# A change to a kernel

A Trainium2 kernel in raw Bass. Each change is traced through the code before it is run; then its result is given, and at the end why.

## The inputs

From the reference program:

~~~python
D_MODEL = 2048
BATCH = 1
SEQ = 256
DEPTH = 1
MLA_HEADS = 8
MLA_Q_RANK = 768
MLA_KV_RANK = 512
MLA_NOPE = 128
MLA_ROPE = 64
MLA_V = 128
ROPE_THETA = 10000.0
Q_BLOCK = 128
NSA_HEADS = 8
NSA_GROUPS = 2
NSA_HPG = NSA_HEADS // NSA_GROUPS
NSA_DK = 192
NSA_DV = 128
CMP_LEN = 32
CMP_STRIDE = 16
CMP_HIDDEN = 256
SLC_LEN = 64
SLC_TOPN = 16
WINDOW = 512
N_BRANCH = 3
NSA_Q_BLOCK = 64
REL_BUCKETS = 32
REL_MAX_DIST = 128
D_FF = 5632
EPS = 1e-6
MIX_WIDTH = MLA_HEADS * MLA_V + NSA_HEADS * NSA_DV
IN_SPLITS = (
    MLA_Q_RANK,
    MLA_KV_RANK,
    MLA_ROPE,
    NSA_HEADS * NSA_DK,
    N_BRANCH * NSA_GROUPS * NSA_DK,
    N_BRANCH * NSA_GROUPS * NSA_DV,
    NSA_HEADS * N_BRANCH,
)
D_IN = sum(IN_SPLITS)
kernel_name = 'hybrid_mla_nsa_macaron_adaln'
_drawn_inputs = setup_inputs
def setup_inputs(seed: int = 0) -> dict:
    key = jax.random.key(seed)
    keys = iter(jax.random.split(key, 40))
    L, D = DEPTH, D_MODEL
    def nrm(shape, s=1.0):
        return jax.random.normal(next(keys), shape, jnp.float32) * s
    def w(shape, fan_in, s=1.0):
        return nrm(shape, s * fan_in ** -0.5)
    def gain(shape):
        return 1.0 + nrm(shape, 0.02)
    return {
        'x': nrm((BATCH, SEQ, D)),
        'c': nrm((BATCH, D)),
        'w_ada': w((L, D, 9 * D), D, 0.5),
        'b_ada': nrm((L, 9 * D), 0.02),
        'norm_ffn1': gain((L, D)),
        'w1_gate': w((L, D, D_FF), D),
        'w1_up': w((L, D, D_FF), D),
        'w1_down': w((L, D_FF, D), D_FF),
        'norm_mix': gain((L, D)),
        'w_in': w((L, D, D_IN), D),
        'mla_q_norm': gain((L, MLA_Q_RANK)),
        'w_uq': w((L, MLA_Q_RANK, MLA_HEADS * (MLA_NOPE + MLA_ROPE)), MLA_Q_RANK),
        'mla_kv_norm': gain((L, MLA_KV_RANK)),
        'w_ukv': w((L, MLA_KV_RANK, MLA_HEADS * (MLA_NOPE + MLA_V)), MLA_KV_RANK),
        'pe_cmp_k': nrm((L, CMP_LEN, NSA_DK), 0.1),
        'w_cmp_k1': w((L, CMP_LEN * NSA_DK, CMP_HIDDEN), CMP_LEN * NSA_DK),
        'w_cmp_k2': w((L, CMP_HIDDEN, NSA_DK), CMP_HIDDEN),
        'pe_cmp_v': nrm((L, CMP_LEN, NSA_DV), 0.1),
        'w_cmp_v1': w((L, CMP_LEN * NSA_DV, CMP_HIDDEN), CMP_LEN * NSA_DV),
        'w_cmp_v2': w((L, CMP_HIDDEN, NSA_DV), CMP_HIDDEN),
        'rel_bias': nrm((REL_BUCKETS, NSA_HEADS), 0.1),
        'w_out': w((L, MIX_WIDTH, D), MIX_WIDTH),
        'norm_ffn2': gain((L, D)),
        'w2_gate': w((L, D, D_FF), D),
        'w2_up': w((L, D, D_FF), D),
        'w2_down': w((L, D_FF, D), D_FF),
        'norm_final': gain((D,)),
    }
def setup_inputs(seed=0):
    import zlib
    import numpy as np
    out = dict(_drawn_inputs(seed))
    spreads = {}
    factors = {'b_ada': 3.779,
     'norm_ffn1': 8.0,
     'norm_mix': 8.0,
     'mla_q_norm': 8.0,
     'mla_kv_norm': 8.0,
     'pe_cmp_k': 8.0,
     'w_cmp_k1': 3.644,
     'w_cmp_k2': 3.633,
     'pe_cmp_v': 40.092,
     'rel_bias': 24.502,
     'norm_ffn2': 23.001,
     'norm_final': 8.504}
    for name, (base, spread) in spreads.items():
        noise = np.random.default_rng([zlib.crc32(name.encode()), seed]).standard_normal(out[name].shape)
        drawn = base * np.exp(spread * noise) if base else spread * noise
        out[name] = __import__('jax').numpy.asarray(drawn.astype(out[name].dtype))
    for name, factor in factors.items():
        out[name] = (out[name] * factor).astype(out[name].dtype)
    return out
~~~

## The kernel

This version passes the check below. Parts that the changes do not touch are left out, as marked.

~~~python
from contextlib import ExitStack
import numpy as np
import concourse.bass as bass
from concourse import mybir
P = 128
F32 = mybir.dt.float32
F32R = mybir.dt.float32r
ALU = mybir.AluOpType
ACT = mybir.ActivationFunctionType
AX = mybir.AxisListType
D, SEQ, FF = 2048, 256, 5632
TT = SEQ // P
KD = D // P
KF = FF // P
CW = 512
Q_RANK, KV_RANK, ROPE, NOPE, VD = 768, 512, 64, 128, 128
HEADS = 8
DK = NOPE + ROPE
GROUPS, HPG = 2, 4
CMP_LEN, CMP_STRIDE, CMP_HID = 32, 16, 256
N_CMP = (SEQ - CMP_LEN) // CMP_STRIDE + 1
# ... lines 22 to 26 left out
C_Q, C_KV, C_KR = 0, Q_RANK, Q_RANK + KV_RANK
C_NQ = C_KR + ROPE
# ... lines 29 to 33 left out
RING = 4
ADA_CHUNKS = 9 * D // CW
START_CHUNKS = 8
START_STEPS = KD // 2 + 1
CMP_PANELS = 24
STAGES = {"gu0": (FF // CW, KD), "dn0": (D // CW, KF // 2), "win": (D_IN // CW + 1, KD // 2),
          "uq": (HEADS * DK // CW, Q_RANK // P // 2), "ukv": (HEADS * 2 * P // CW, KV_RANK // P // 2),
          "wout": (D // CW, KD // 2), "gu1": (FF // CW, KD), "dn1": (D // CW, KF // 2)}
def slot_of(stage, j, last):
    if stage in ("uq", "ukv"):
        return min(range(RING), key=lambda s: last[s])
    panels = STAGES[stage][1]
# ... lines 46 to 49 left out
def count_panels():
    table, uses, last, n = {}, [0] * RING, [None] * RING, 0
    for stage, (units, panels) in STAGES.items():
        for u in range(units):
            for j in range(panels):
                s = slot_of(stage, j, last)
                uses[s] += 1
                table[stage, u, j] = (n, uses[s], last[s], s)
# ... lines 58 to 67 stand in the diff
        of[stage, u] = [(q + e, a) for e, a in enumerate(accs)]
        q += len(accs)
    assert q == ADA_CHUNKS
# ... lines 71 to 77 stand in the diff
            step += START_STEPS if stage == "start" else KD
    steps[ADA_CHUNKS] = step
    return of, before, steps
PANELS = count_panels()
ADA_OF, ADA_BEFORE, ADA_STEPS = count_chunks()
LATE = ADA_OF["late", 0][0][0]
class Unit:
    def __init__(self, stage, first, i=None, step=1, times=1):
        self.stage, self.first, self.i, self.step, self.times = stage, first, i, step, times
    def at(self, f):
        v = [f(self.first + r * self.step) for r in range(self.times)]
        if self.i is None or self.times == 1:
            return v[0]
        by = v[1] - v[0]
        assert all(b - a == by for a, b in zip(v, v[1:])), (self.stage, v)
        return self.i * by + v[0]
# ... lines 94 to 103 left out
def units(eng, stage, first, last, step=1):
    times = (last - first) // step
    assert times * step == last - first
    with eng.Fori(0, times) as i:
        for e in range(step):
            yield Unit(stage, first + e, i, step, times)
def before(U):
    return Unit(U.stage, U.first - 1, U.i, U.step, U.times)
# ... lines 112 to 133 left out
def decoder_layer(nc, x, c, w_ada, b_ada, norm_ffn1, w1_gate, w1_up, w1_down, norm_mix, w_in,
# ... lines 135 to 140 left out
    bias_scratch = nc.dram_tensor("bias_by_distance", (HEADS + 1, P, 384), F32, kind="Internal")
# ... lines 142 to 147 left out
    w_ada_t = tiles(w_ada[0])
    x_t = x[0].rearrange("(t p) n -> p t n", p=P)
    out_t = out[0].rearrange("(t p) n -> p t n", p=P)
    with ExitStack() as ctx:
        def sb(name, shape, dt=F32, within=ctx):
            return within.enter_context(nc.sbuf_tensor(name, shape, dt))
# ... lines 154 to 156 left out
        ones = sb("ones", [P, P])
# ... lines 158 to 161 left out
        ada_raw = sb("ada_raw", [P, RING, 2 * CW])
        mod_cols = sb("mod_cols", [P, 9 * KD])
        VROWS = {"ffn1": 0, "mix": 16, "ffn2": 32, "q": 48, "kv": 54, "c": 58}
        NV = 58 + KD
        v_cols = sb("v_cols", [P, NV])
        silu_c = sb("silu_c", [P, KD])
        scale_cols = sb("scale_cols", [P, KD])
        stat = sb("stat", [P, 6, 4])
        norm_tmp = sb("norm_tmp", [P, 2, CW])
        with ExitStack() as s:
            acc = sb("ada_acc", [P, 2, CW], within=s)
# ... lines 173 to 180 stand in the diff
        with ExitStack() as s:
            probs = sb("probs", [P, 2, 3 * P], within=s)
        sg_hold = sb("sg_hold", [P, TT, CW])
        with ExitStack() as s:
            hT_hi = sb("hT_hi", [P, KD, SEQ], F32R, within=s)
            hT_lo = sb("hT_lo", [P, KD, SEQ], F32R, within=s)
        with ExitStack() as s:
# ... lines 188 to 194 stand in the diff
            rope_sb = sb("rope_sb", [P, TT, 2, ROPE // 2], within=s)
            row_max = sb("row_max", [P, 24, 2], within=s)
            neg_max = sb("neg_max", [P, 24, 2], within=s)
# ... lines 198 to 202 left out
        with ExitStack() as s:
# ... lines 204 to 206 left out
            rev_sb = sb("rev_sb", [HEADS + 1, 384], within=s)
# ... lines 208 to 238 left out
        NSA = 2 * HEADS
        ps = ctx.enter_context(nc.psum_tensor("ps", [P, 8, CW], F32))
        T_BANK, ADA_BANK, MISC_BANK = 4, 6, 7
        raw_landed = [sem(f"raw_landed{s}") for s in range(RING)]
        hi_done, lo_done, mm_done = sem("hi_done"), sem("lo_done"), sem("mm_done")
        ada_landed = [sem(f"ada_landed{s}") for s in range(RING)]
        b_landed = [sem(f"b_landed{s}") for s in range(2)]
        acc_step = sem("acc_step")
        acc_turned, mod_done = sem("acc_turned"), sem("mod_done")
        const_landed, x_landed, rel_landed = sem("const_landed"), sem("x_landed"), sem("rel_landed")
        rel_set = sem("rel_set")
        ones_set, rows_set = sem("ones_set"), sem("rows_set")
        v_turned, v_done, silu_c_done = sem("v_turned"), sem("v_done"), sem("silu_c_done")
        rev_mm, rev_done, rev_stored = sem("rev_mm"), sem("rev_done"), sem("rev_stored")
        dve_step, pool_step = sem("dve_step"), sem("pool_step")
        gu = [{n: sem(f"{n}{f}") for n in ("silu_done", "prod_done", "prod_turned", "actT_hi_done",
                                          "actT_lo_done")} for f in range(2)]
        nrm = {n: {m: sem(f"{m}_{n}") for m in ("squares", "mean", "root", "xn_done", "turned", "tmp_done",
# ... lines 257 to 259 left out
        res = {n: {m: sem(f"{m}_{n}") for m in ("bank_read", "x_added")} for n in ("dn0", "wout", "dn1")}
        copied = {n: sem(f"copied_{n}") for n in ("win", "uq", "ukv")}
# ... lines 262 to 267 left out
                                 "gates_done", "cmp_scored", "cmp_ready", "cmp_exped",
                                 "cmp_turned", "cmp_copied", "cmp_pv", "cmp_o", "cmp_w_landed",
                                 "rope_landed")}
# ... lines 271 to 277 stand in the diff
        def ada_steps(U, e, n):
            return U.at(lambda u: ADA_STEPS[ADA_OF[U.stage, u][e][0]] + n)
        block = ctx.enter_context(nc.Block())
        @block.sync
        def _(sp):
            def load(U, j, src, width=CW):
                free = U.slot_free(j)
                if free is not None:
                    sp.wait_ge(lo_done, free)
                dst = raw[:, U.slot(j), :].rearrange("p (k n) -> p k n", k=2)[:, :, 0:width]
                sp.dma_start(dst, src).then_inc(raw_landed[U.slot(j)], 16)
# ... lines 289 to 321 stand in the diff
                    p = j - ada_after.get(U.stage, 0)
                    if 0 <= p < 8 * len(chunks):
                        load_ada(U, p // 8, p % 8)
                    panel(U, j)
            def gate_up(f):
                def panel(U, j):
                    load(U, j, columns((gate_w, up_w)[j % 2][f], j // 2 * 2, U))
                return panel
# ... lines 330 to 352 stand in the diff
            for U in units(sp, "dn0", 1, STAGES["dn0"][0]):
                load_unit(U, rows_of(down_w[0]))
            load_unit(Unit("win", 0), rows_of(w_in_t))
            for U in units(sp, "win", 1, STAGES["win"][0] - 1, 2):
                load_unit(U, rows_of(w_in_t))
            load_unit(Unit("win", STAGES["win"][0] - 1), rows_of(w_in_t, LAST_W))
            sp.wait_ge(copied["win"], 1)
            sp.dma_start(w2k[:, :, :], tiles(w_cmp_k2[0])).then_inc(A["cmp_w_landed"], 16)
            sp.dma_start(w2v[:, :, :], tiles(w_cmp_v2[0])).then_inc(A["cmp_w_landed"], 16)
# ... lines 362 to 367 left out
            for m in range(CMP_PANELS):
                l0 = m % 8 * 4
                if m < RING:
                    sp.wait_ge(acc_step, ADA_STEPS[LATE])
                else:
                    sp.wait_ge(A["cw_used"], m - RING + 1)
                rows, src = [(P, k1[0:P]), (ROPE, k1[P:DK]), (P, v1)][m // 8]
                sp.dma_start(ada_raw[0:rows, m % RING, :].rearrange("p (l n) -> p l n", l=4),
                             src[:, l0:l0 + 4, :]).then_inc(ada_landed[m % RING], 16)
                if m == RING:
                    sp.wait_ge(mm_done, Unit("win", STAGES["win"][0] - 1).done(KD // 2 - 1))
                    sp.dma_start(rope_sb[:, :, :, :], rope_c).then_inc(A["rope_landed"], 16)
                    sp.wait_ge(rev_stored, 16)
# ... lines 381 to 394 stand in the diff
            for a, b in ((1, 5), (5, STAGES["gu1"][0])):
                for U in units(sp, "gu1", a, b):
                    load_unit(U, gate_up(1))
            load_unit(Unit("dn1", 0), rows_of(down_w[1]))
            sp.wait_ge(gat[2]["gate_b_done"], 4)
# ... lines 400 to 403 left out
            for t in range(TT):
                for h in range(2):
                    sp.wait_ge(final_done, 2 * t + h + 1)
# ... lines 407 to 410 left out
        def _(pool):
# ... lines 412 to 451 left out
        def _(pe):
# ... lines 453 to 456 left out
            def panel(U, j, T, k, bank, first, last, width=CW, tile_ready=None):
                pe.wait_ge(lo_done, U.done(j))
                s = U.slot(j)
                for t in range(TT):
                    if tile_ready is not None:
                        tile_ready(t)
                    for kk in range(2):
                        mm = three(ps[:, bank + t, 0:width], T[0][:, k + kk, t * P:(t + 1) * P],
                                   T[1][:, k + kk, t * P:(t + 1) * P],
                                   w_hi[:, s, kk * CW:kk * CW + width], w_lo[:, s, kk * CW:kk * CW + width],
                                   first and kk == 0, last and kk == 1)
                mm.then_inc(mm_done, 1)
            def turn_ada(U, e):
                q = U.at(lambda u: ADA_OF[U.stage, u][e][0])
                a = ADA_OF[U.stage, U.first][e][1]
                pe.wait_ge(acc_step, ada_steps(U, e, START_STEPS if U.stage == "start" else KD))
                if not (U.stage == "start" and U.first == 0):
                    pe.wait_ge(mod_done, q)
# ... lines 475 to 492 stand in the diff
                    pe.wait_ge(nrm[n]["T_lo_done" if n == "o" else "tmp_done"], r - nb + 1)
                for kk in range(2):
                    for t in range(TT):
                        dst = ps[:, T_BANK + r % nb, (kk * TT + t) * P:(kk * TT + t + 1) * P]
                        if src is None:
                            k = 2 * r + kk
                            mm = pe.matmul(dst, x_sb[:, t, k * P:(k + 1) * P], diag_r[:, t, :], start=True, stop=True)
                        else:
                            mm = pe.transpose(dst, src(2 * r + kk, t), ident[:, :])
                mm.then_inc(nrm[n]["turned"], 1)
# ... lines 503 to 506 left out
            def turn_products(f, U):
                pe.wait_ge(gu[f]["prod_done"], U.at(lambda u: 2 * u + 2))
                for b in range(2):
                    for kk in range(2):
                        for t in range(TT):
                            mm = pe.transpose(ps[:, T_BANK + b, (kk * TT + t) * P:(kk * TT + t + 1) * P],
                                              act_sg[:, t, (2 * b + kk) * P:(2 * b + kk + 1) * P], ident[:, :])
                    mm.then_inc(gu[f]["prod_turned"], 1)
            def gate_up_unit(f, U, fresh):
                prev = None if U.first == 0 else before(U)
                for j in range(KD):
                    if fresh:
                        r = j // 2
                        if j % 2 == 0:
                            rounds_ahead(NORM_OF[U.stage], r)
                            pe.wait_ge(nrm[NORM_OF[U.stage]]["T_lo_done"], r + 1)
                    elif j == 0:
                        pe.wait_ge(gu[f]["silu_done"], U.at(lambda u: 2 * u))
                    elif j == 1:
                        pe.wait_ge(gu[f]["prod_done"], U.at(lambda u: 2 * u))
                    panel(U, j, (hT_hi, hT_lo), j // 2 * 2, 2 * (j % 2), j < 2, j >= KD - 2)
                    if j == 13 and (U.stage, U.first) in ADA_OF:
                        turn_ada(U, 0)
                    if not fresh and j == 1:
                        turn_products(f, prev)
# ... lines 532 to 557 left out
            pe.transpose(ps[:, MISC_BANK, 0:NV], v_rows[:, :], ident[0:NV, 0:NV]).then_inc(v_turned, 1)
            pe.wait_ge(rel_landed, 16)
            pe.wait_ge(ones_set, 1)
# ... lines 561 to 579 stand in the diff
            for U in units(pe, "dn0", 1, D // CW):
                down_unit(0, U)
            def project_in(U, width=CW):
                L = STAGES["win"][1]
                for j in range(L):
                    def tile_ready(t):
                        if j == 0 and U.first > 0:
                            pe.wait_ge(copied["win"], U.at(lambda u: 2 * (u - 1) + t + 1))
                        elif j == 0:
                            pe.wait_ge(res["dn0"]["bank_read"], 2 * (D // CW))
# ... lines 590 to 602 left out
            for r in range(3):
                if r > 0:
                    pe.wait_ge(A["kT_copied"], 2 * r)
                for i in range(2):
                    for t in range(TT):
                        k0 = C_NK + (2 * r + i) * DK
                        cols = slice(i * SEQ + t * P, i * SEQ + (t + 1) * P)
                        pe.transpose(ps[:, T_BANK, cols], proj[:, t, k0:k0 + P], ident[:, :])
                        mm = pe.transpose(ps[0:ROPE, T_BANK + 1, cols], proj[:, t, k0 + P:k0 + DK], ident[:, :])
# ... lines 612 to 617 left out
            for g in range(GROUPS):
                for t in range(TT):
                    mm = pe.transpose(ps[:, 2, g * SEQ + t * P:g * SEQ + (t + 1) * P],
# ... lines 621 to 760 left out
            def times_v(u):
# ... lines 762 to 764 left out
                for t in range(TT):
                    for kt in range(t + 1):
# ... lines 767 to 771 left out
                        mm = pe.matmul(ps[:, u % 2, t * P:(t + 1) * P], probsT[:, u % 2, (t + kt) * P:(t + kt + 1) * P],
                                       v, start=kt == 0, stop=kt == t)
                mm.then_inc(A["pv_done"], 1)
            def turn_cmp():
                pe.wait_ge(A["qk_copied"], 2 * HEADS)
                pe.wait_ge(A["qr_copied"], HEADS)
                for t in range(TT):
                    pe.wait_ge(A["cmp_exped"], t + 1)
                    for g in range(GROUPS):
                        mm = pe.transpose(ps[:, T_BANK + t, g * P:(g + 1) * P], cmp_p[:, t, g * P:(g + 1) * P],
# ... lines 782 to 790 left out
            last = NSA + HEADS
# ... lines 792 to 806 left out
            def project_out(U):
                L = STAGES["wout"][1]
                for j in range(L):
                    def tile_ready(t):
                        if j == 0 and U.first > 0:
                            pe.wait_ge(res["wout"]["bank_read"], U.at(lambda u: 2 * (u - 1) + t + 1))
                        elif j == 0:
                            pe.wait_ge(A["o_done"], 2 * last)
                    if U.first == 0:
                        rounds_ahead("o", j, o_tile)
                        pe.wait_ge(nrm["o"]["T_lo_done"], j + 1)
                        if 2 <= j <= 5:
                            gate_broadcast(1, j - 2)
                    panel(U, j, (hT_hi, hT_lo), 2 * j, 0, j == 0, j == L - 1, CW, tile_ready)
            pe.wait_ge(A["pT_copied"], last)
            pe.wait_ge(A["o_done"], 2 * last)
# ... lines 823 to 828 stand in the diff
            pe.wait_ge(res["wout"]["bank_read"], 2 * (D // CW))
            gate_up_unit(1, Unit("gu1", 0), True)
            for a, b in ((1, 5), (5, FF // CW)):
                for U in units(pe, "gu1", a, b):
# ... lines 833 to 837 left out
        def _(act):
            def hi(U, j):
                s = U.slot(j)
                act.wait_ge(raw_landed[s], U.landed(j))
                free = U.slot_free(j)
                if free is not None:
                    act.wait_ge(mm_done, free)
                act.activation(part(U, w_hi, s), part(U, raw, s), ACT.Copy).then_inc(hi_done, 1)
# ... lines 846 to 855 left out
            def load_root_table():
                act.activation(stat[:, 5, 3:4], ones[:, 0:1], ACT.Sqrt)
            def root(n, w):
                act.wait_ge(nrm[n]["mean"], 1)
                act.activation(stat[:, 2, 0:w], stat[:, 1, 0:w], ACT.Sqrt).then_inc(nrm[n]["root"], 1)
# ... lines 861 to 868 left out
            def round_hi(n, r, T, k):
                if n == "o":
                    act.wait_ge(nrm[n]["turned"], r + 1)
                    src = ps[:, T_BANK + r % NBANKS[n], :]
                else:
                    act.wait_ge(nrm[n]["tmp_done"], r + 1)
                    src = norm_tmp[:, r % 2, :]
                act.activation(T[:, k:k + 2, :].rearrange("p k n -> p (k n)"), src, ACT.Copy)\
                   .then_inc(nrm[n]["T_hi_done"], 1)
# ... lines 878 to 887 left out
            dma = act.dma_start
            dma(ident[:, :], ident_c).then_inc(const_landed, 16)
# ... lines 890 to 894 left out
            dma(bucket_sb[:, :], bucket_c).then_inc(const_landed, 16)
            dma(pe_sb[:, 0:DK], pe_cmp_k[0]).then_inc(const_landed, 16)
            dma(pe_sb[:, DK:DK + VD], pe_cmp_v[0]).then_inc(const_landed, 16)
            dma(x_sb[:, :, :], x_t).then_inc(x_landed, 16)
            act.wait_ge(rel_set, 2)
# ... lines 900 to 908 stand in the diff
                load_root_table()
                x_squares(n, added, last_chunk)
                root(n, TT)
                round_hi(n, 0, hT_hi, 0)
                round_hi(n, 1, hT_hi, 2)
                for j in range(2, STAGES[U.stage][1]):
                    if j % per == 0 and j // per >= 2:
                        round_hi(n, j // per, hT_hi, j // per * 2)
                    hi(U, j)
            def gate_up_unit(f, U):
                for j in range(KD):
                    hi(U, j)
                    if j == 1:
                        silu(f, before(U))
                    if j == 3:
                        actT(f, before(U))
            def down_unit(f, U):
                for j in range(STAGES[U.stage][1]):
                    hi(U, j)
                    if U.first == 0:
                        if j == 1:
                            silu(f, Unit(f"gu{f}", FF // CW - 1))
                        if j == 3:
                            actT(f, Unit(f"gu{f}", FF // CW - 1))
                        if j in (10, 12, 14, 16):
# ... lines 934 to 943 stand in the diff
            down_unit(0, Unit("dn0", 0))
            for U in units(act, "dn0", 1, D // CW):
                down_unit(0, U)
# ... lines 947 to 990 left out
            def copy_q(u):
# ... lines 992 to 1002 left out
                else:
                    act.activation(qkT[:, e % 2, :], ps[:, T_BANK, :], ACT.Copy).then_inc(A["qk_copied"], 1)
            def exps(u):
                act.wait_ge(A["neg_done"], u + 1)
                for t in range(TT):
                    sl = slice(t * P, t * P + (t + 1) * P)
                    act.activation(probs[:, u % 2, sl], probs[:, u % 2, sl], ACT.Exp, bias=neg_max[:, u, t:t + 1],
                                   scale=SCALE, accum_out=row_sum[:, u, t:t + 1]).then_inc(A["exped"], 1)
            def copy_p(u):
# ... lines 1012 to 1019 stand in the diff
                if s < last:
                    copy_q(s)
                if 0 <= s - 1 < last:
# ... lines 1023 to 1056 left out
        def _(dve):
            steps = 0
            def then_wait(ins):
                nonlocal steps
                steps += 1
                ins.then_inc(dve_step, 1)
                dve.wait_ge(dve_step, steps)
            def lo(U, j):
                s = U.slot(j)
                dve.wait_ge(hi_done, U.done(j))
                dve.tensor_tensor(part(U, w_lo, s), part(U, raw, s), part(U, w_hi, s).bitcast(F32), ALU.subtract)\
                   .then_inc(lo_done, 1)
            def add_ada(U, e, p):
                q = U.at(lambda u: ADA_OF[U.stage, u][e][0])
                q0, a = ADA_OF[U.stage, U.first][e]
                slot = p % RING
                dve.wait_ge(ada_landed[slot], U.at(lambda u: 16 * ada_use(ADA_OF[U.stage, u][e][0], p)))
                for kk in range(2):
                    k = 2 * p + kk
                    step = p + kk if U.stage == "start" else k
                    if k == 0:
                        dve.wait_ge(b_landed[a], U.at(lambda u: 16 * (ADA_BEFORE[ADA_OF[U.stage, u][e][0]][0] + 1)))
                        if ADA_BEFORE[q0][1] is not None:
                            dve.wait_ge(acc_turned, U.at(lambda u: ADA_BEFORE[ADA_OF[U.stage, u][e][0]][1] + 1))
                    else:
                        dve.wait_ge(acc_step, ada_steps(U, e, step))
# ... lines 1083 to 1101 stand in the diff
                w = parts[-1][1]
                for i, (a, b, size) in enumerate(parts):
                    ins = dve.tensor_scalar(stat[:, 1, a:b], stat[:, 0, a:b], 1.0 / size, EPS, ALU.mult, ALU.add)
                ins.then_inc(nrm[n]["mean"], 1)
                dve.wait_ge(nrm[n]["root"], 1)
                v, root, r, e, out_ = (stat[:, i, 0:w] for i in (1, 2, 3, 4, 5))
                then_wait(dve.reciprocal(r, root))
                then_wait(dve.tensor_tensor(e, r, r, ALU.mult))
                then_wait(dve.tensor_tensor(e, e, v, ALU.mult))
                then_wait(dve.tensor_scalar(e, e, -0.5, 1.5, ALU.mult, ALU.add))
                then_wait(dve.tensor_tensor(out_, r, e, ALU.mult))
# ... lines 1113 to 1116 left out
            def norm_x(n):
                x_rstd(n)
                for t in range(TT):
                    ins = dve.tensor_scalar(diag_r[:, t, :], ident[:, :], stat[:, 5, t:t + 1], None, ALU.mult)
                ins.then_inc(nrm[n]["xn_done"], 1)
            def make_scale(n, seg, mods):
                dve.wait_ge(mod_done, mods)
                g0 = VROWS[n]
                then_wait(dve.scalar_tensor_tensor(scale_cols[:, :], mod_cols[:, seg * KD:(seg + 1) * KD], 1.0,
                                                   v_cols[:, g0:g0 + KD], ALU.add, ALU.mult))
            def round_tmp(n, r, shift):
                dve.wait_ge(nrm[n]["turned"], r + 1)
                if r >= 2:
                    dve.wait_ge(nrm[n]["T_lo_done"], r - 1)
                for kk in range(2):
                    k = 2 * r + kk
                    dst, src = (a[:, kk * SEQ:(kk + 1) * SEQ]
                                for a in (norm_tmp[:, r % 2, :], ps[:, T_BANK + r % NBANKS[n], :]))
                    if n == "mla":
                        ins = dve.tensor_scalar(dst, src, v_cols[:, VROWS["q"] + k:VROWS["q"] + k + 1], None, ALU.mult)
                    else:
                        ins = dve.tensor_scalar(dst, src, scale_cols[:, k:k + 1],
                                                mod_cols[:, shift * KD + k:shift * KD + k + 1], ALU.mult, ALU.add)
                ins.then_inc(nrm[n]["tmp_done"], 1)
# ... lines 1141 to 1172 left out
            def gate_diag(f, c, seg):
                if c >= 2:
                    dve.wait_ge(gat[f]["gate_mm"], c - 1)
                for b in range(4):
                    col = seg * KD + 4 * c + b
# ... lines 1178 to 1183 left out
            dve.wait_ge(v_turned, 1)
            dve.tensor_copy(v_cols[:, :], ps[:, MISC_BANK, 0:NV]).then_inc(v_done, 1)
            dve.wait_ge(rev_mm, 1)
# ... lines 1187 to 1197 stand in the diff
                make_scale(n, scale, mods)
                prev()
                norm_x(n)
                round_tmp(n, 0, shift)
                round_tmp(n, 1, shift)
                for j in range(2, STAGES[U.stage][1]):
                    if j % per == 0 and j // per >= 2:
                        round_tmp(n, j // per, shift)
                    lo(U, j)
                    if U.stage == "gu0":
                        ada_between(U, j)
# ... lines 1209 to 1218 left out
            def gate_up_unit(f, U):
                for j in range(KD):
                    lo(U, j)
                    if j == 1:
                        product(f, before(U))
                    if j == 3:
                        actT_low(f, before(U))
                    ada_between(U, j)
            def down_unit(f, U):
                L = STAGES[U.stage][1]
                for j in range(L):
                    lo(U, j)
                    if j == 1:
                        if U.first == 0:
                            product(f, Unit(f"gu{f}", FF // CW - 1))
                        else:
                            residual(before(U), gate_b, L)
                    if j == 3:
                        if U.first == 0:
                            actT_low(f, Unit(f"gu{f}", FF // CW - 1))
# ... lines 1239 to 1245 stand in the diff
            for U in units(dve, "dn0", 1, D // CW):
                down_unit(0, U)
            fresh_unit(Unit("win", 0), "mix", 3, 4, 20, 1,
                       lambda: residual(Unit("dn0", D // CW - 1), gate_b, KF // 2))
# ... lines 1250 to 1340 left out
            def outputs(u):
# ... lines 1342 to 1349 left out
                for t in range(TT):
                    dst, src = o[:, t, h * VD:(h + 1) * VD], ps[:, u % 2, t * P:(t + 1) * P]
                    if nsa and u % 2:
                        dve.wait_ge(A["o_done"], 2 * u)
                        ins = dve.scalar_tensor_tensor(dst, src, coef[:, u, t:t + 1], dst, ALU.mult, ALU.add)
# ... lines 1355 to 1390 left out
            last = NSA + HEADS
            for s in range(last + 3):
# ... lines 1393 to 1400 left out
                if 0 <= s - 1 < last:
                    maxima(s - 1)
                if s == last + 2:
# ... lines 1404 to 1409 stand in the diff
            gate_diag(1, 0, 5)
            U = Unit("wout", 0)
            for j in range(RING, 8):
                o_lo(j)
                lo(U, j)
# ... lines 1415 to 1426 stand in the diff
                    gate_up_unit(1, U)
            down_unit(1, Unit("dn1", 0))
            for U in units(dve, "dn1", 1, D // CW):
# ... lines 1430 to 1433 left out
            for t in range(TT):
                for h in range(2):
                    sl = slice(h * D // 2, (h + 1) * D // 2)
                    dve.scalar_tensor_tensor(x_sb[:, t, sl], x_sb[:, t, sl], stat[:, 5, t:t + 1], final_b[:, sl],
                                             ALU.mult, ALU.mult).then_inc(final_done, 1)
# ... lines 1439 to 1461 left out
~~~

## The check

Each version is built for the chip and then run in the instruction-level simulator with its race detector on. The run must end, and the outputs must be finite and agree with the reference within bounds. A version can fail by a data race, a semaphore race, a deadlock, NaN or inf, wrong values, a read of memory that it has not written, or a refusal by the build. The simulator fills memory that was never written with NaN and refuses most reads of bytes that still belong to an earlier tile.

## Change 1, to the kernel above

~~~diff
--- before.py
+++ after.py
@@ -58,10 +58,12 @@
                 last[s] = n
                 n += 1
     return table
+def ada_column(q):
+    return q % 2 * (START_CHUNKS // 2) + q // 2 if q < START_CHUNKS else q
 def count_chunks():
     of = {("start", u): [(u, u % 2)] for u in range(START_CHUNKS)}
-    where = ([("gu0", u, [0]) for u in range(STAGES["gu0"][0])] + [("dn0", u, [0, 1]) for u in range(4)]
-             + [("win", u, [0]) for u in (1, 3, 5, 7)] + [("late", 0, [1])]
+    where = ([("gu0", u, [0]) for u in range(1, STAGES["gu0"][0])] + [("dn0", u, [0, 1]) for u in range(4)]
+             + [("win", u, [0]) for u in (1, 3, 5, 7)] + [("late", 0, [1]), ("late", 1, [0])]
              + [("gu1", u, [0]) for u in range(1, 5)])
     q = START_CHUNKS
     for stage, u, accs in where:
@@ -71,7 +73,10 @@
     before, steps, uses, last, step = {}, {}, [0, 0], [None, None], 0
     for (stage, _), chunks in of.items():
         for q, a in chunks:
-            before[q] = (uses[a], q - 1 if stage in ("win", "late", "gu1") else last[a])
+            if stage in ("start", "dn0"):
+                before[q] = (uses[a], last[a], None if last[a] is None else steps[last[a]] + 1)
+            else:
+                before[q] = (uses[a], q - 1, step - KD + 1)
             uses[a] += 1
             last[a] = q
             steps[q] = step
@@ -173,8 +178,6 @@
             b_row = sb("b_row", [P, 2, CW], within=s)
         with ExitStack() as s:
             rope_tmp = sb("rope_tmp", [P, 4, HEADS // 2 * ROPE // 2], within=s)
-        with ExitStack() as s:
-            probsT = sb("probsT", [P, 2, 3 * P], within=s)
         small_hold = sb("small_hold", [P, 4, CW])
         with ExitStack() as s:
             act_sg = sb("silu_gate", [P, TT, CW], within=s)
@@ -188,7 +191,11 @@
             gate_b = sb("gate_b", [P, D], within=s)
             final_b = sb("final_b", [P, D], within=s)
         with ExitStack() as s:
-            cqT = [sb(f"cqT_{n}", [P, 6, SEQ], F32R, within=s) for n in ("hi", "lo")]
+            with ExitStack() as s2:
+                cqT = [sb(f"cqT_{n}", [P, 6, SEQ], F32R, within=s2) for n in ("hi", "lo")]
+            with ExitStack() as s2:
+                probsT = sb("probsT", [P, 2, 3 * P], within=s2)
+            cq_hold = sb("cq_hold", [P, 2, 6 * SEQ], within=s)
             ckvT = [sb(f"ckvT_{n}", [P, 4, SEQ], F32R, within=s) for n in ("hi", "lo")]
             bias = sb("bias_toeplitz", [P, HEADS + 1, SEQ], within=s)
             krT = sb("krT", [ROPE, SEQ], within=s)
@@ -271,7 +278,8 @@
         final_done, final_b_landed, stored = sem("final_done"), sem("final_b_landed"), sem("stored")
         NORM_OF = {"gu0": "ffn1", "win": "mix", "gu1": "ffn2", "wout": "o"}
         ada_after = {"gu0": 4, "dn0": 4, "win": 0, "gu1": 4}
-        NBANKS = {"ffn1": 2, "mix": 3, "ffn2": 2, "mla": 2, "o": 3}
+        NBANKS = {"ffn1": 1, "mix": 3, "ffn2": 2, "mla": 2, "o": 3}
+        ROW_BANK = (MISC_BANK, T_BANK + 1)
         ada_by_pe = sem("ada_by_pe")
         def ada_use(q, p):
             return 2 * q + p // RING + 1 + (CMP_PANELS // RING if q >= LATE else 0)
@@ -289,33 +297,27 @@
             def columns(w, k, U, width=CW):
                 return w[:, k:k + 2, bass.ds(U.at(lambda u: u * CW), width)]
             def load_ada(U, e, p):
-                q = U.at(lambda u: ADA_OF[U.stage, u][e][0])
-                _, a = ADA_OF[U.stage, U.first][e]
-                q0 = ADA_OF[U.stage, U.first][e][0]
+                col = U.at(lambda u: ada_column(ADA_OF[U.stage, u][e][0]))
+                q0, a = ADA_OF[U.stage, U.first][e]
                 if p == 0:
                     if ADA_BEFORE[q0][1] is not None:
-                        sp.wait_ge(acc_step, U.at(lambda u: ADA_STEPS[ADA_BEFORE[ADA_OF[U.stage, u][e][0]][1]] + 1))
+                        sp.wait_ge(acc_step, U.at(lambda u: ADA_BEFORE[ADA_OF[U.stage, u][e][0]][2]))
                     else:
                         sp.wait_ge(rows_set, 1)
-                    sp.dma_start(b_row[0:1, a, :], b_ada[0:1, bass.ds(q * CW, CW)]).then_inc(b_landed[a], 16)
+                    sp.dma_start(b_row[0:1, a, :], b_ada[0:1, bass.ds(col * CW, CW)]).then_inc(b_landed[a], 16)
                 if U.stage == "start":
-                    r = U.at(lambda u: u)
+                    r = U.first
                     if p % 2:
                         if U.first > 0 or p >= RING:
                             sp.wait_ge(ada_by_pe, r * 4 + (p - RING + 1) // 2)
                     elif U.first > 0 or p >= RING:
                         sp.wait_ge(acc_step, r * START_STEPS + (p - RING + 2 if p >= RING else p - RING + 1))
-                elif q0 == START_CHUNKS and p < RING:
-                    if p % 2:
-                        sp.wait_ge(ada_by_pe, 4 * START_CHUNKS)
-                    else:
-                        sp.wait_ge(acc_step, ADA_STEPS[START_CHUNKS])
                 elif q0 == LATE and p < RING:
                     sp.wait_ge(A["cw_used"], CMP_PANELS - RING + p + 1)
                 else:
                     sp.wait_ge(acc_step, ada_steps(U, e, 2 * (p - RING + 1)))
                 sp.dma_start(ada_raw[:, p % RING, :].rearrange("p (k n) -> p k n", k=2),
-                             w_ada_t[:, 2 * p:2 * p + 2, bass.ds(q * CW, CW)]).then_inc(ada_landed[p % RING], 16)
+                             w_ada_t[:, 2 * p:2 * p + 2, bass.ds(col * CW, CW)]).then_inc(ada_landed[p % RING], 16)
             def load_unit(U, panel):
                 chunks = ADA_OF.get((U.stage, U.first), [])
                 for j in range(STAGES[U.stage][1]):
@@ -330,23 +332,15 @@
             def rows_of(w, width=CW):
                 return lambda U, j: load(U, j, columns(w, 2 * j, U, width), width)
             first = Unit("gu0", 0)
-            load_ada(Unit("start", 0), 0, 0)
-            for p in range(1, RING):
-                load_ada(Unit("start", 0), 0, p)
-            for j in range(RING):
+            panels = iter(range(KD))
+            for q in range(START_CHUNKS):
+                for p in range(8):
+                    load_ada(Unit("start", q), 0, p)
+                    if q >= 1 and p in (1, 5):
+                        gate_up(0)(first, next(panels))
+            for j in panels:
                 gate_up(0)(first, j)
-            for p in range(RING, 8):
-                load_ada(Unit("start", 0), 0, p)
-            for p in range(8):
-                load_ada(Unit("start", 1), 0, p)
-            for U in units(sp, "start", 2, START_CHUNKS, 2):
-                for p in range(8):
-                    load_ada(U, 0, p)
-            for j in range(RING, STAGES["gu0"][1]):
-                p = j - ada_after["gu0"]
-                if 0 <= p < 8:
-                    load_ada(first, 0, p)
-                gate_up(0)(first, j)
+            sp.wait_ge(acc_step, ADA_STEPS[START_CHUNKS])
             for U in units(sp, "gu0", 1, STAGES["gu0"][0]):
                 load_unit(U, gate_up(0))
             load_unit(Unit("dn0", 0), rows_of(down_w[0]))
@@ -381,14 +375,18 @@
                     sp.dma_start(bias[:, :, :], bass.AP(tensor=bias_scratch, offset=P - 1,
                                                         ap=[[383, P], [P * 384, HEADS + 1], [1, SEQ]]))\
                         .then_inc(A["bias_landed"], 16)
-            late = Unit("late", 0)
             for i, (U, j, w) in enumerate(small[RING:]):
                 rows_of(w)(U, j)
                 if i < 8:
-                    load_ada(late, 0, i)
+                    load_ada(Unit("late", 0), 0, i)
             def out_rows(U, j):
                 load(U, j, columns(w_out_t, (2 * j + HEADS) % KD, U))
-            load_unit(Unit("wout", 0), out_rows)
+            for j in range(RING):
+                out_rows(Unit("wout", 0), j)
+            for p in range(8):
+                load_ada(Unit("late", 1), 0, p)
+            for j in range(RING, STAGES["wout"][1]):
+                out_rows(Unit("wout", 0), j)
             for U in units(sp, "wout", 1, STAGES["wout"][0]):
                 load_unit(U, out_rows)
             load_unit(Unit("gu1", 0), gate_up(1))
@@ -475,18 +473,16 @@
                 for b in range(4):
                     mm = pe.transpose(ps[:, ADA_BANK, b * P:(b + 1) * P], acc[:, a, b * P:(b + 1) * P], ident[:, :])
                 mm.then_inc(acc_turned, 1)
-            def start_ada(U, prev):
-                q = U.at(lambda u: u)
-                bank = 2 + U.first % 2
+            def start_ada(q, after):
                 for p in (1, 3, 5, 7):
                     pe.wait_ge(ada_landed[p % RING], q * 32 + 16 * (p // RING + 1))
                     for kk in range(2):
                         k = 2 * p + kk
-                        mm = pe.matmul(ps[0:1, bank, :], silu_c[:, k:k + 1], ada_raw[:, p % RING, kk * CW:(kk + 1) * CW],
-                                       start=k == 2, stop=k == KD - 1)
+                        mm = pe.matmul(ps[0:1, ROW_BANK[q % 2], :], silu_c[:, k:k + 1],
+                                       ada_raw[:, p % RING, kk * CW:(kk + 1) * CW], start=k == 2, stop=k == KD - 1)
                     mm.then_inc(ada_by_pe, 1)
-                    if p == 1 and prev is not None:
-                        turn_ada(prev, 0)
+                    if p in after:
+                        after[p]()
             def turn_norm(n, r, src):
                 nb = NBANKS[n]
                 if r >= nb:
@@ -561,19 +557,34 @@
             pe.matmul(ps[0:HEADS + 1, T_BANK + 1, 0:384], rel_sb[:, :], bucket_sb[:, :], start=True, stop=True)\
                 .then_inc(rev_mm, 1)
             pe.wait_ge(silu_c_done, 1)
-            start_ada(Unit("start", 0), None)
-            start_ada(Unit("start", 1), Unit("start", 0))
-            for U in units(pe, "start", 2, START_CHUNKS, 2):
-                start_ada(U, before(U))
-            turn_ada(Unit("start", START_CHUNKS - 1), 0)
+            def turn_start(q):
+                turn_ada(Unit("start", q), 0)
+            def first_panel(j, more=None):
+                if j % 2 == 0:
+                    pe.wait_ge(nrm["ffn1"]["T_lo_done"], j // 2 + 1)
+                panel(Unit("gu0", 0), j, (hT_hi, hT_lo), j // 2 * 2, 2 * (j % 2), j < 2, j >= KD - 2)
+                if more is not None:
+                    turn_norm("ffn1", more, None)
+            start_ada(0, {})
+            pe.wait_ge(rev_done, 1)
+            start_ada(1, {1: lambda: turn_start(0)})
+            pe.wait_ge(nrm["ffn1"]["xn_done"], 1)
+            turn_norm("ffn1", 0, None)
+            for q in range(2, START_CHUNKS, 2):
+                a = 2 * (q - 2)
+                start_ada(q, {1: lambda: turn_start(q - 1), 3: lambda: turn_norm("ffn1", q - 1, None),
+                              5: lambda: first_panel(a), 7: lambda: first_panel(a + 1, q)})
+                start_ada(q + 1, {1: lambda: turn_start(q), 3: lambda: first_panel(a + 2),
+                                  7: lambda: first_panel(a + 3)})
+            turn_start(START_CHUNKS - 1)
+            turn_norm("ffn1", KD // 2 - 1, None)
+            for j in range(KD - 4, KD):
+                first_panel(j)
             def first_rounds(n, src=None):
                 if src is None:
                     pe.wait_ge(nrm[n]["xn_done"], 1)
                 for r in range(NBANKS[n]):
                     turn_norm(n, r, src)
-            pe.wait_ge(rev_done, 1)
-            first_rounds("ffn1")
-            gate_up_unit(0, Unit("gu0", 0), True)
             for U in units(pe, "gu0", 1, FF // CW):
                 gate_up_unit(0, U, False)
             down_unit(0, Unit("dn0", 0))
@@ -823,6 +834,8 @@
             pe.wait_ge(A["cmp_o"], 2 * HEADS)
             first_rounds("o", o_tile)
             project_out(Unit("wout", 0))
+            pe.wait_ge(nrm["o"]["T_lo_done"], KD // 2)
+            turn_ada(Unit("late", 1), 0)
             for U in units(pe, "wout", 1, STAGES["wout"][0]):
                 project_out(U)
             first_rounds("ffn2")
@@ -900,9 +913,6 @@
             dma(rel_sb[0:BUCKETS, 0:HEADS], rel_bias).then_inc(rel_landed, 16)
             act.wait_ge(v_done, 1)
             act.activation(silu_c[:, :], v_cols[:, VROWS["c"]:NV], ACT.Silu).then_inc(silu_c_done, 1)
-            act.wait_ge(rev_done, 1)
-            dma(bias_scratch.ap(), rev_sb[:, :].unsqueeze(1).broadcast_to([HEADS + 1, P, 384]))\
-                .then_inc(rev_stored, 16)
             def fresh_unit(n, U, per, added, last_chunk):
                 hi(U, 0)
                 hi(U, 1)
@@ -934,10 +944,23 @@
                             gate_copy(2 * f, (j - 10) // 2, gate_b, 0.5)
                     elif j == 3:
                         x_squares(("mix", "final")[f], res[U.stage]["x_added"], before(U))
+            act.wait_ge(ones_set, 1)
+            load_root_table()
             act.wait_ge(x_landed, 16)
-            for u in range(D // CW - 1):
+            for u in range(D // CW):
                 x_squares("ffn1", None, Unit("dn0", u))
-            fresh_unit("ffn1", Unit("gu0", 0), 2, None, Unit("dn0", D // CW - 1))
+            root("ffn1", TT)
+            for j in range(0, KD, 4):
+                hi(Unit("gu0", 0), j)
+                hi(Unit("gu0", 0), j + 1)
+                round_hi("ffn1", j // 2, hT_hi, j)
+                round_hi("ffn1", j // 2 + 1, hT_hi, j + 2)
+                if j == KD - 4:
+                    act.wait_ge(rev_done, 1)
+                    dma(bias_scratch.ap(), rev_sb[:, :].unsqueeze(1).broadcast_to([HEADS + 1, P, 384]))\
+                        .then_inc(rev_stored, 16)
+                hi(Unit("gu0", 0), j + 2)
+                hi(Unit("gu0", 0), j + 3)
             act.wait_ge(rev_stored, 16)
             for U in units(act, "gu0", 1, FF // CW):
                 gate_up_unit(0, U)
@@ -1012,8 +1035,6 @@
                 act.wait_ge(A["p_turned"], u + 1)
                 if u >= 2:
                     act.wait_ge(A["pv_done"], u - 1)
-                elif u == 0:
-                    act.wait_ge(pool_step, 18 * TT)
                 act.activation(probsT[:, u % 2, :], ps[:, 6 + u % 2, 0:3 * P], ACT.Copy).then_inc(A["pT_copied"], 1)
             last = NSA + HEADS
             for s in range(last + 3):
@@ -1083,19 +1104,21 @@
                     dve.scalar_tensor_tensor(acc[:, a, :], ada_raw[:, slot, kk * CW:(kk + 1) * CW], silu_c[:, k:k + 1],
                                              b_row[:, a, :] if k == 0 else acc[:, a, :], ALU.mult, ALU.add)\
                        .then_inc(acc_step, 1)
-            def start_chunk(U, prev):
+            def start_chunk(q, after):
+                U = Unit("start", q)
                 for p in (0, 2, 4, 6):
                     add_ada(U, 0, p)
-                    if p == 2 and prev is not None:
-                        sum_ada(prev, 0)
-                a, q = U.first % 2, U.at(lambda u: u)
+                    if p in after:
+                        after[p]()
                 dve.wait_ge(ada_by_pe, q * 4 + 4)
                 dve.wait_ge(acc_step, ada_steps(U, 0, START_STEPS - 1))
-                dve.tensor_tensor(acc[0:1, a, :], acc[0:1, a, :], ps[0:1, 2 + a, :], ALU.add).then_inc(acc_step, 1)
+                dve.tensor_tensor(acc[0:1, q % 2, :], acc[0:1, q % 2, :], ps[0:1, ROW_BANK[q % 2], :], ALU.add)\
+                   .then_inc(acc_step, 1)
             def sum_ada(U, e):
                 q = U.at(lambda u: ADA_OF[U.stage, u][e][0])
                 dve.wait_ge(acc_turned, q + 1)
-                dve.tensor_reduce(mod_cols[:, bass.ds(q * 4, 4)],
+                col = U.at(lambda u: ada_column(ADA_OF[U.stage, u][e][0]))
+                dve.tensor_reduce(mod_cols[:, bass.ds(col * 4, 4)],
                                   ps[:, ADA_BANK, :].rearrange("p (b n) -> p b n", b=4), AX.X, ALU.add)\
                    .then_inc(mod_done, 1)
             def rstd(n, parts):
@@ -1187,11 +1210,31 @@
             dve.tensor_scalar(rev_sb[:, :], ps[0:HEADS + 1, T_BANK + 1, 0:384], 1.0 / SCALE, None, ALU.mult)\
                .then_inc(rev_done, 1)
             dve.wait_ge(silu_c_done, 1)
-            start_chunk(Unit("start", 0), None)
-            start_chunk(Unit("start", 1), Unit("start", 0))
-            for U in units(dve, "start", 2, START_CHUNKS, 2):
-                start_chunk(U, before(U))
-            sum_ada(Unit("start", START_CHUNKS - 1), 0)
+            def sum_start(q):
+                sum_ada(Unit("start", q), 0)
+            def first_features(i):
+                cols = slice(4 * i, 4 * i + 4)
+                g0 = VROWS["ffn1"]
+                dve.wait_ge(mod_done, 2 * i + 2)
+                then_wait(dve.scalar_tensor_tensor(scale_cols[:, cols], mod_cols[:, KD + 4 * i:KD + 4 * i + 4], 1.0,
+                                                   v_cols[:, g0 + 4 * i:g0 + 4 * i + 4], ALU.add, ALU.mult))
+                round_tmp("ffn1", 2 * i, 0)
+            def first_lo(*panels):
+                for j in panels:
+                    lo(Unit("gu0", 0), j)
+            start_chunk(0, {})
+            start_chunk(1, {2: lambda: sum_start(0)})
+            norm_x("ffn1")
+            for q in range(2, START_CHUNKS, 2):
+                a = 2 * (q - 2)
+                start_chunk(q, {2: lambda: (sum_start(q - 1), first_features(q // 2 - 1)),
+                                4: lambda: first_lo(a, a + 1), 6: lambda: round_tmp("ffn1", q - 1, 0)})
+                start_chunk(q + 1, {2: lambda: sum_start(q), 4: lambda: first_lo(a + 2), 6: lambda: first_lo(a + 3)})
+            sum_start(START_CHUNKS - 1)
+            first_features(START_CHUNKS // 2 - 1)
+            first_lo(KD - 4, KD - 3)
+            round_tmp("ffn1", KD // 2 - 1, 0)
+            first_lo(KD - 2, KD - 1)
             def fresh_unit(U, n, shift, scale, mods, per, prev):
                 lo(U, 0)
                 lo(U, 1)
@@ -1239,7 +1282,6 @@
                     if U.first == 0 and j in (6, 8, 10, 12):
                         gate_diag(2 * f, (j - 6) // 2, 2 + 6 * f)
                     ada_between(U, j)
-            fresh_unit(Unit("gu0", 0), "ffn1", 0, 1, START_CHUNKS, 2, lambda: None)
             for U in units(dve, "gu0", 1, FF // CW):
                 gate_up_unit(0, U)
             down_unit(0, Unit("dn0", 0))
@@ -1404,6 +1446,10 @@
                     cmp_outputs(0)
                 if 0 <= s - 3 < last:
                     outputs(s - 3)
+                if s == 2:
+                    dve.wait_ge(pool_step, 18 * TT)
+                if 2 <= s < 10:
+                    add_ada(Unit("late", 1), 0, s - 2)
             cmp_outputs(1)
             for r in range(4):
                 o_lo(r)
@@ -1415,12 +1461,13 @@
                 if j < 7:
                     gate_diag(1, j - 3, 5)
             gate2 = kv_mla[:, 0, :]
+            sum_ada(Unit("late", 1), 0)
             for U in units(dve, "wout", 1, D // CW):
                 for j in range(8):
                     lo(U, j)
                     if j == 1:
                         residual(before(U), gate2, 8)
-            fresh_unit(Unit("gu1", 0), "ffn2", 6, 7, LATE + 1, 2,
+            fresh_unit(Unit("gu1", 0), "ffn2", 6, 7, LATE + 2, 2,
                        lambda: residual(Unit("wout", D // CW - 1), gate2, 8))
             for a, b in ((1, 5), (5, FF // CW)):
                 for U in units(dve, "gu1", a, b):
~~~

### Trace

1. Hunks in order.
- `ada_column` permutes start chunks. `count_chunks` drops the chunk in gu0 unit 0, adds `("late", 1, [0])`, and gives `before` a third field.
- SBUF: `probsT` moves from the `small_hold` overlay to the `cqT` overlay under `cq_hold`.
- `NBANKS["ffn1"]` becomes 1; `ROW_BANK = (7, 5)`.
- SP: new waits and column in `load_ada`; start chunks interleave with gu0 unit 0; one wait on 72; late 1 loads inside wout 0.
- PE: `start_ada(q, after)`, `first_panel`, and a turn of late 1 after wout 0.
- ACT: the `bias_scratch` DMA moves later, `ones_set` wait, explicit gu0 unit 0, and `pool_step` wait removed from `copy_p`.
- DVE: `start_chunk` callbacks, `first_features`, late 1 adds at s=2..9, `sum_ada(late 1)`, `LATE + 2`.

2. Chunk totals. Start 8 + gu0 10 + dn0 8 + win 4 + late 2 + gu1 4 = 36 = 9*2048/512, so the assert holds. gu0 has q 8..17, dn0 18..25, win 26..29, late 30 and 31, gu1 32..35. Mix needs segments 3 and 4, chunks 12..19, and waits for 20. ffn2 needs chunks 24..31 and waits `LATE + 2` = 32. Both agree.

3. Column permutation. q=0,1,2,7 give columns 0,4,1,7. The bias slice, weight slice and `mod_cols` destination all use `col`. `first_features(i)` waits for `2*i + 2`, so chunks 2i and 2i+1 have written shift columns 4i..4i+3 and scale columns 16+4i..19+4i. It reads exactly those, and rounds 2i, 2i+1 use k=4i..4i+3. The `then_wait` covers `scale_cols`.

4. Is `before[...][2]` right and affine? ADA_STEPS[8]=72, so q=8 waits 57. Chunk 6 read `b_row[0]` at step 55, and SP already waited for 72. q=9: 88-16+1=73, the first step of chunk 8. dn0 q=19 waits steps[7]+1=64, the `b_row[1]` read of chunk 7. q=31 waits steps[30]+1, after chunk 29 read `b_row[0]`. q=32 waits steps[31]+1. Differences are constant over each loop: 16 in gu0, win and gu1, and 32 for dn0 units 1..3. The assert in `at` holds.

5. Ring of `ada_raw` in the start phase. For q=2, p=0 waits 18-3=15, which is chunk 1's step 6, the last read of p=4. p=2 waits 17, p=4 waits 20, p=6 waits 22. Odd panels wait `ada_by_pe` 7, 8, 9, 10. Each is the last reader of its slot. For q=8, the old special case is gone; would steps[8]-6=66 miss PE's last odd panels? The new wait on 72 covers it: step 72 follows the DVE wait for `ada_by_pe` 32.

6. PSUM in the start phase. Panels use 0..3, norm rounds 4, rows 7 and 5, chunk turns 6. Bank 7 held `v_rows` transposed; PE waits `silu_c_done`, which follows `v_done`. Bank 5 held the reversed bias; `pe.wait_ge(rev_done, 1)` precedes `start_ada(1)`. Chunk 2 reuses bank 7 after `turn_start(0)` waited for step 9, the DVE read. Chunk 3 reuses bank 5 after `turn_start(1)`. Interleaved groups are in separate banks, so the zero region of one start flag (2 KiB bank by quadrant in the Trainium skill's "PSUM — Partial Sum Buffer") reaches no other group.

7. Can the interleaving lock? Trip q=2: PE p=1, turn chunk 1; DVE after p=2 sums it, makes features 0, and needs `turned` 1, given before the loop. PE after p=3 turns round 1, needing `tmp_done` 1, just given. PE after p=5 wants panel 0: `lo_done` 1 and `T_lo_done` 1. DVE does lo 0,1 after p=4; ACT did hi 0,1 after `root`, whose mean came from `norm_x`. SP's p=6 and p=7 need step 22 and `ada_by_pe` 10, both earlier. PE p=7 increments before `first_panel(1, 2)`, whose turn of round 2 needs `tmp_done` 2, given by DVE after p=6 before it waits for 12. No cycle.

8. Trip q=3: SP's j=4 load waits for lo 0, done in trip 2. PE after p=3 wants panel 2; DVE gives lo 2 after p=4. SP's p=4 needs step 29, and p=5 needs count 13 from PE p=1. ACT reaches hi 2 after `round_hi` 1, fed by trip 2. Panel 3 follows DVE p=6. Trip q=4: j=6 waits lo 2, j=7 waits lo 3. Round 3 needs `tmp_done` 3, given by `first_features(1)` after DVE p=2. ACT gives hi 4,5 before round 2, and panels 0,1 freed their slots.

9. Last trips. q=6 turns rounds 5 and 6 and runs panels 8,9; q=7 runs 10,11. SP loads 12,13 there, then 14,15 after lo 10,11. Then DVE does round 6, lo 12,13, round 7, lo 14,15; PE turns round 7 after `tmp_done` 7. ACT has hi 12,13, rounds 6,7, hi 14,15. Rounds 0..7 and panels 0..15 each occur once, in order. The lambdas are called within their own iteration, so late binding of `q` and `a` is harmless.

10. ACT start. `load_root_table` reads `ones`, guarded by the new `ones_set` wait. Four squares precede `root`, as before in count. The scratch output of `x_squares` stands in left-out lines. The `rev_sb` DMA still follows `rev_done`, and `rev_stored` is still awaited before gu0 unit 1.

11. SBUF overlay. `cqT` is 2*6*256*4 = 12288 bytes; `cq_hold` is also 12288. `probsT` is 3072 bytes, inside `cqT_hi` (6144). Does ACT overwrite query operands still in use? Writes wait `p_turned` from PE. The old wait for all 36 rope steps before `copy_p(0)` suggests uq finished before this attention phase; the PE lines that place uq are left out. PE matmuls complete in program order per the Trainium skill's "TensorE: Matmul & The Clock Gate".

12. Late 1 uses acc 0. `rope_tmp` is 4*128 floats = 2048 bytes and aliases `acc[:,0]`. The guard moved to DVE: `dve.wait_ge(pool_step, 18 * TT)` at s==2, before the first add in that same trip. `b_row` starts 4096 bytes in, so its zero rows survive. `probsT` no longer aliases acc, which would have collided with adds at s=2..9.

13. Late 1 loads: p=0 waits steps[31]-6 = steps[30]+10, after late 0's p=4. p=3 waits steps[31]; p=4 waits steps[31]+2, from DVE at s=2. Slot counts continue as 2q + p//4 + 1 + 6. SP may stall at p=4..7, but wout panels 4..7 are only used by DVE after the attention loop.

14. Turn of late 1 writes bank 6, which "o" rounds use since `NBANKS["o"]` is 3. `T_lo_done` 8 before it covers rounds 2 and 5, and orders earlier probability copies. DVE reaches `sum_ada` after all eight wout lo panels and `o_lo`, so PE can finish unit 0 and turn. `mod_done` 31 comes from late 0, whose sum is in left-out lines. The bank of `gate_broadcast` is also left out. gu1 chunk 32 then waits `acc_turned` 32.

15. Weighing. No printed line yields a race, cycle or wrong index. The riskiest new access is the DVE write of `acc[:,0]` over `rope_tmp` during attention, closed by the `pool_step` wait at s==2; next is the `probsT` alias over `cqT_hi`, resting on the PE order before `p_turned`. The residual risk sits in left-out lines. The forecast is a pass.

Verdict before the run: it passes the check (chance of passing: 82 in 100).

### Result

The version passed the check.

## Why change 1 passed

A near version failed with a data race:

~~~text
RaceCondition: Single-core race (core 0)
READ(ones) without proper synchronization with prior op WRITE(ones) which is Pool instruction #6, but this READ is only synchronized with Pool instructions through #4.
Prior Instruction I-1827 :  PL Memset out=[dt.float32@ones_set:[[128, 128], [1, 128]]] mode=Const constant=1065353216  update:S[ones_set]++1
Current Instruction I-6620 : ACT Activation wait:S[x_landed]>=16 out=[dt.float32@stat_set+23:[[24, 128], [1, 1]]] in=[dt.float32@ones_set:[[128, 128], [1, 1]], 0, 1, 0] func=ActivationFunctionType.Sqrt 
~~~

From that version to this one:

~~~diff
--- before.py
+++ after.py
@@ -945,6 +945,7 @@
                     elif j == 3:
                         x_squares(("mix", "final")[f], res[U.stage]["x_added"], before(U))
+            act.wait_ge(ones_set, 1)
+            load_root_table()
             act.wait_ge(x_landed, 16)
-            load_root_table()
             for u in range(D // CW):
                 x_squares("ffn1", None, Unit("dn0", u))
~~~

The place that could most easily have broken is ACT's first read of `ones`. `load_root_table()` reads `ones[:, 0:1]`, which a Pool memset writes with an increment of `ones_set`.

Before the change, ACT ran `act.wait_ge(rev_done, 1)` first. That gave an indirect order: PE waits for `ones_set` before the matmul that increments `rev_mm`, DVE waits for `rev_mm`, and DVE then increments `rev_done`. The change moves that wait and its DMA down to `if j == KD - 4:`, so the cover is gone. The new `act.wait_ge(ones_set, 1)` directly before `load_root_table()` replaces it.

The near version lacked that line and read after `act.wait_ge(x_landed, 16)` only. The message names the pair: I-1827, the Pool memset of `ones`, Pool instruction #6, against I-6620, the ACT Sqrt activation. ACT was synchronized with Pool only through #4. `x_landed` counts a DMA and says nothing about Pool.

The deciding rule comes from the message: a read needs synchronization that reaches the write itself. The overview skill page agrees that engines synchronize only through semaphores. Whether the near version would read stale bytes on a chip is not run.

The trace in hindsight. The forecast was right. Step 10 decided it: "guarded by the new `ones_set` wait" is the access that the near version raced on. It did not say that the moved `rev_done` wait had carried the order before, and step 15 ranked other accesses as riskier. The recounts hold: 36 chunks, 72 start steps, waits 57, 64, 15 and 22, 12288 bytes for `cq_hold` and 3072 for `probsT`. Step 11 rested on a guess about where `uq` ends, and steps 10 and 14 on left-out lines for the squares scratch, the late 0 sum and the `gate_broadcast` bank. The pass settles those doubts for the simulator only.

To carry over. When a wait is moved later on an engine, list every read between its old and new place and check which writers it had covered indirectly, here the Pool memset of `ones` behind `rev_done`. Each such read needs a wait that still reaches its writer.
